# A change to a kernel

A Trainium2 kernel in raw Bass. Each change is traced through the code before it is run; then its result is given, and at the end why.

## The inputs

From the reference program:

~~~python
D_MODEL = 1024
BATCH = 1
SEQ = 256
DEPTH = 2
N_EVEN = (DEPTH + 1) // 2
N_ODD = DEPTH // 2
RMS_EPS = 1e-6
SSM_GROUP = 16
SSM_GROUPS = D_MODEL // SSM_GROUP
SSM_STATE = 64
SSM_CHUNK = 128
DT_MIN = 1e-3
DT_MAX = 1e-1
MLA_HEADS = 16
MLA_NOPE = 64
MLA_ROPE = 32
MLA_V = 64
MLA_QK = MLA_NOPE + MLA_ROPE
MLA_Q_RANK = 384
MLA_KV_RANK = 256
ROPE_THETA = 10000.0
Q_BLOCK = 128
FFN_DIM = 2816
N_EXPERTS = 8
TOP_K = 2
EXPERT_DIM = 1792
kernel_name = 'hybrid_s5_mla_moe_sandwich_adaln'
~~~

The reference program's inputs, by name, type and shape:

~~~text
x: float32 [1, 256, 1024]
c: float32 [1, 1024]
positions: int32 [1, 256]
norm_g: float32 [2, 4, 1024]
w_ada: float32 [2, 1024, 6144]
b_ada: float32 [2, 6144]
ssm_a_re: float32 [1, 64, 64]
ssm_a_im: float32 [1, 64, 64]
ssm_log_dt: float32 [1, 64]
ssm_b_re: float32 [1, 64, 64, 16]
ssm_b_im: float32 [1, 64, 64, 16]
ssm_c_re: float32 [1, 64, 16, 64]
ssm_c_im: float32 [1, 64, 16, 64]
ssm_d: float32 [1, 1024]
ssm_w_glu: float32 [1, 1024, 2048]
ffn_w_in: float32 [1, 1024, 5632]
ffn_w_out: float32 [1, 2816, 1024]
mla_w_in: float32 [1, 1024, 672]
mla_q_norm: float32 [1, 384]
mla_kv_norm: float32 [1, 256]
mla_w_uq: float32 [1, 384, 1536]
mla_w_ukv: float32 [1, 256, 2048]
mla_w_o: float32 [1, 1024, 1024]
moe_w_router: float32 [1, 1024, 8]
moe_b_router: float32 [1, 8]
moe_w_in: float32 [1, 8, 1024, 3584]
moe_w_out: float32 [1, 8, 1792, 1024]
~~~

## The kernel

This version passes the check below. Parts that the changes do not touch are left out, as marked.

~~~python
import math
from contextlib import ExitStack
import numpy as np
import concourse.bass as bass
from concourse import mybir
F32, F32R, I32, U32 = mybir.dt.float32, mybir.dt.float32r, mybir.dt.int32, mybir.dt.uint32
ALU, ACT, AX = mybir.AluOpType, mybir.ActivationFunctionType, mybir.AxisListType
P = 128
D = 1024
DT = D // P
SEQ = 256
TT = SEQ // P
EPS = 1e-6
NG, GH, NS, L = 64, 16, 64, 8
NJ = SEQ // L
GI = NG // 2
Y_ORDER = (0, 1, 4, 5, 2, 3, 6, 7)
FFN, NE, ED, FB = 2816, 8, 1792, 256
# ... lines 19 to 25 left out
NEG = -1e30
RING = 6
UNIT = 2048
NSEC = 12
# ... lines 30 to 35 left out
PI_SAFE = 3.1415925
def ADA_PER_STEP(t):
    return 2 if t else 4
def raw_stream():
    s = [("ada", n) for n in range(24)]
    w = iter(range(10 ** 6))
    s += [("w", next(w)) for _ in range(8)]
    ada = list(range(24, 48))
    for step in range(FSTEPS + 1):
        for _ in range(2 if step == 0 else 1 if step == FSTEPS else 3):
            s.append(("w", next(w)))
        if step < FSTEPS:
            for _ in range(ADA_PER_STEP(step)):
                s.append(("ada", ada.pop(0)))
    assert not ada
    n_rest = 12 + NE * MSTEPS * 3
    s += [("w", next(w)) for _ in range(n_rest)]
    return s
STREAM = raw_stream()
V_GLU = 0
V_FFN = 8
V_MLA = V_FFN + 3 * FSTEPS
V_MOE = V_MLA + 12
V_ALL = V_MOE + 3 * MSTEPS * NE
RAW_OF_ADA = {n: r for r, (k, n) in enumerate(STREAM) if k == "ada"}
RAW_OF_W = {n: r for r, (k, n) in enumerate(STREAM) if k == "w"}
def loads_of(kind, n):
    if kind == "ada" or V_MLA <= n < V_MOE:
        return 1
    if n < V_FFN:
        return 2
    m, steps = (n - V_FFN, FSTEPS) if n < V_MLA else (n - V_MOE, MSTEPS * NE)
    return 1 if m == 3 * steps - 1 or (m >= 2 and (m + 1) % 3 == 2) else 2
RAW_COUNT, _slots = [], [0] * RING
for _r, (_k, _n) in enumerate(STREAM):
    _slots[_r % RING] += 16 * loads_of(_k, _n)
    RAW_COUNT.append(_slots[_r % RING])
def program(nc, x_in, c_in, pos_in, norm_g, w_ada, b_ada, a_re, a_im, log_dt, b_re, b_im, c_re, c_im, d_in,
            w_glu, ffn_in, ffn_out, mla_in, q_norm, kv_norm, w_uq, w_ukv, w_o, w_router, b_router,
            moe_in, moe_out, out):
    ctx = ExitStack()
    with ctx:
        KB = 1024
        BASE = 16512
        def at(name, shape, kb, dtype=F32):
            return nc.alloc_sbuf_tensor_at(name, shape, dtype, offset=BASE + int(kb * KB))
        def sem(name):
            return ctx.enter_context(nc.semaphore(name))
        def scratch(name, shape):
            return nc.dram_tensor(name, shape, F32, kind="Internal").ap()
        RAW = at("raw", [P, RING, UNIT], 0)
        HI = at("w_hi", [P, RING, UNIT], 48, F32R)
        LO = at("w_lo", [P, RING, UNIT], 96, F32R)
        RTC = [at("s5_in_map_re", [P, GI, P], 48), at("s5_in_map_im", [P, GI, P], 96)]
        G = at("s5_g", [P, 2, GI, NJ], 56)
        M = at("s5_chunk_map", [P, NG, P], 64)
        S = at("s5_state", [P, 2, GI, NJ], 104)
        O = at("s5_out_map", [P, 2, GI, L + 1, GH], 112)
        TAB = at("s5_phase", [P, 2, GI, NJ], 148)
        XN0 = at("xn0", [P, TT, D], 156)
        U = at("s5_u", [P, NG, NJ], 156)
# ... lines 97 to 103 stand in the diff
        SHIFT = at("s5_shift", [P, 2, 3 * GH], 179)
        TURN = at("s5_turns", [P, 3, 8, GI], 112)
        YR = at("s5_y", [P, DT, L, NJ], 148)
        YT = at("y_t", [P, DT, SEQ], 56)
        BN = at("b_nat", [P, 2, GI, GH], 116)
        CN = at("c_nat", [P, 2, 4, 2, NS], 120)
        CT = at("c_t", [P, 2, GI, GH], 172)
        PW = at("a_pow", [P, 2, GI, L + 1], 176)
        PWR = at("a_pow_rev", [P, 2, GI, L], 132.5)
        SM = at("s5_small", [P, 36, GI], 134.5)
        ROWS = at("param_rows", [96, P], 139)
        AROWS = at("a_rows", [96, 2, NS], 139.5)
        LDT = at("ldt_rows", [96, 2], 140)
        AT = at("a_t", [P, 96], 140.5)
        X = at("x", [P, TT, D], 144)
        TOK = at("tok", [P, TT, D], 152)
        AH = at("act_hi", [P, DT, SEQ], 160, F32R)
        AL = at("act_lo", [P, DT, SEQ], 168, F32R)
        H32 = at("act_f32", [P, DT, SEQ], 176)
        JUNK = at("junk", [P, 2, D], 176)
        JUNK0 = at("junk0", [P, 2, D], 188)
        RES = at("res_tmp", [P, 4, 512], 176)
        SG = at("glu_sig", [P, 2, TT, FB], 184)
        GTH = at("gt_hi", [P, 4, SEQ], 184, F32R)
        GTL = at("gt_lo", [P, 4, SEQ], 188, F32R)
        FS = at("ffn_silu", [P, 4, SEQ], 176)
        FP = at("ffn_prod", [P, 4, SEQ], 180)
        GROW = at("gate_row", [P, D], 192)
        WIDE = at("ada_wide", [P, 2, 256], 196)
        MROW = at("mod_rows", [4, 2, 256], 198)
        BROW = at("bias_rows", [4, 2, 256], 200)
        NROW = at("norm_rows", [4, 2, 256], 202)
        Q = at("q_tok", [P, TT, H, QK], 144)
        PR = at("mla_proj", [P, TT, PROJ], 152)
        CQH = at("cq_hi", [P, 5, SEQ], 160, F32R)
        CQL = at("cq_lo", [P, 5, SEQ], 165, F32R)
        KF = at("k_tok", [P, TT, H, QK], 176)
        VV = at("v_tok", [P, TT, H, VD], 188)
        OTH = at("o_hi", [P, DT, SEQ], 160, F32R)
        OTL = at("o_lo", [P, DT, SEQ], 168, F32R)
        QKT = at("qk_t", [QK, 2, 2, SEQ], 156)
        PB = at("probs", [P, 2, 384], 196)
        PTB = at("probs_t", [P, 2, 384], 199)
        RTM = at("rope_tmp", [P, 4, H, HALF], 199)
        C32 = at("cq_f32", [P, 5, SEQ], 176)
        ROT = at("rope_ang", [P, 8, TT, HALF], 196)
        XEH = at("xe_hi", [P, 2, DT, P], 160, F32R)
        XEL = at("xe_lo", [P, 2, DT, P], 168, F32R)
        ONE = at("one_hot", [P, 2, TT, P], 176)
        HOT = at("hot_cols", [P, 2, 2, TT], 178)
        YACC = at("y_acc", [P, TT, D], 184)
        YSB = at("y_e", [P, D], 192)
        XE32 = at("xe_f32", [P, DT, P], 192)
        EGH = at("e_hi", [P, 2, 2, P], 196, F32R)
        EGL = at("e_lo", [P, 2, 2, P], 198, F32R)
        ESI = at("e_silu", [P, 2, FB], 200)
        EPR = at("e_prod", [P, 2, FB], 202)
        TRI = at("tri", [P, P], 196)
        ONES = at("ones", [P, P], 196.5)
        WR = at("w_router_sb", [P, DT, NE], 197)
        LGT = at("lg_t", [NE, SEQ], 197.5)
# ... lines 165 to 175 left out
        MOD = at("mod_t", [P, NSEC, DT], kc + .875)
        CS = at("rope_cs", [P, 2, TT, HALF], kc + 1.25)
        ST = at("stats", [P, 32], kc + 1.5)
# ... lines 179 to 183 left out
        PS = ctx.enter_context(nc.psum_tensor("ps", [P, 8, 512], F32))
# ... lines 185 to 197 left out
        WSL = at("slot_w", [P, 1], kc + 3.125 + .28125)
# ... lines 199 to 213 left out
        wide_ok, mrow_ok, mod_ps, mod_ok, gate_in, mask_ok = sems("wide_ok mrow_ok mod_ps mod_ok gate_in mask_ok")
        dch, ach, pch = sems("dve_chain act_chain pool_chain")
        dt_ok, tre_ok, ang_ok, fun_ok, bb_ok, shift_ok = sems("dt_ok tre_ok ang_ok fun_ok bb_ok shift_ok")
        rblk_ok, rt_ps, rt_ok, o_ok, strip_ps, strip_ok, m_zero, tab_ok = sems(
            "rblk_ok rt_ps rt_ok o_ok strip_ps strip_ok m_zero tab_ok")
        m_in = [sem(f"m_in{i}") for i in range(2)]
        n_ss, n_rt, n_tok, n_ps, n_f32, n_hi, n_lo = sems("n_ss n_rt n_tok n_ps n_f32 n_hi n_lo")
# ... lines 221 to 258 left out
        def step_piece(kind, s, w_in2, w_out2):
# ... lines 260 to 262 left out
            src = w_in2.rearrange("(k p) (g n) -> p k g n", p=P, g=2)
            return ("p (k g n) -> p k g n", dict(k=4, g=2),
                    src[:, 4 * half:4 * half + 4, :, s * FB:(s + 1) * FB])
# ... lines 266 to 313 left out
        def m_blocks(eng, part, rows):
            eng.wait_ge(m_zero, 4)
            eng.wait_ge(strip_ok, 2 * part + 2)
            for i in rows:
                for c4 in range(4):
                    p0 = 32 * c4 + GH * (c4 % 2)
                    eng.dma_start(M[GH * i:GH * (i + 1), 32 * part + c4:32 * part + 32:4, GH * i:P],
                                  STRIPS[part][p0:p0 + GH, :, :, 0:(L - i) * GH].rearrange("p x b n -> p (x b) n")).then_inc(m_in[part], 16)
        @block.sync
        def _(sp):
            r0 = 0
            for src in (norm_g.rearrange("l i (t p) -> (l i t) p", p=P), d_in.rearrange("(t p) -> t p", p=P),
                        c_in.rearrange("a (t p) -> (a t) p", p=P), q_norm.rearrange("(t p) -> t p", p=P),
                        kv_norm.rearrange("(t p) -> t p", p=P)):
                n = src.shape[0]
                sp.dma_start(ROWS[r0:r0 + n, :], src).then_inc(rows_in, 16)
                r0 += n
            sp.dma_start(XN0[:, :, :], x_in[0].rearrange("(t p) n -> p t n", p=P)).then_inc(x_ld, 16)
            def load(slot, n):
                form, dims, src = unit_source(n)
                dst = RAW[:, slot, 0:unit_width(n)]
                dst = dst.rearrange(form, **dims) if dims else dst
                for g in range(dims.get("g", 1)):
                    part = (dst[:, :, g, :], src[:, :, g, :]) if "g" in dims else (dst, src)
                    sp.dma_start(*part).then_inc(raw_in[slot], 16)
            looped = 6 * MSTEPS - 1
            for r, (kind, n) in enumerate(STREAM[:RAW_OF_W[V_MOE + looped]]):
# ... lines 341 to 343 left out
                if r in (RING + 15, RING + 18):
                    m_blocks(sp, (r - RING - 15) // 3, range(0, L, 2))
                slot = r % RING
                if kind == "ada":
                    s, kk = divmod(n, 4)
                    src = w_ada[s // 6, 2 * kk * P:2 * (kk + 1) * P, (s % 6) * D:(s % 6 + 1) * D]
                    sp.dma_start(RAW[:, slot, :].rearrange("p (k n) -> p k n", k=2),
                                 src.rearrange("(k p) n -> p k n", p=P)).then_inc(raw_in[slot], 16)
                else:
                    load(slot, n)
            with sp.Fori(1, NE // 2) as i:
                for m in range(-1, looped):
# ... lines 356 to 359 left out
                    if q < 2:
                        src = moe_in[bass.ds(i * 2 + j, 1), :, :].rearrange("o (k p) (g n) -> p (o k) g n", p=P, g=2)
                        dst = RAW[:, slot, :].rearrange("p (k g n) -> p k g n", k=4, g=2)
                        for g in range(2):
                            sp.dma_start(dst[:, :, g, :], src[:, 4 * q:4 * q + 4, g, s * FB:(s + 1) * FB])\
                                .then_inc(raw_in[slot], 16)
                    else:
                        src = moe_out[bass.ds(i * 2 + j, 1), s * FB:(s + 1) * FB, :].rearrange("o (k p) n -> p (o k) n", p=P)
                        sp.dma_start(RAW[:, slot, :].rearrange("p (k n) -> p k n", k=2), src).then_inc(raw_in[slot], 16)
# ... lines 369 to 385 left out
        def wait_section_free(eng, s):
            if s in GATES:
                eng.wait_ge(gate_out[GATES.index(s)], 16)
            else:
                eng.wait_ge(mod_ok, sum(1 for i in range(s + 1) if i not in GATES))
        @block.gpsimd
        def _(pool):
# ... lines 393 to 404 left out
            link_(pool.tensor_tensor(SHIFT[:, :, GH:2 * GH], blocks[:, 0, :, :], blocks[:, 1, :, :], ALU.add))
            link_(pool.tensor_tensor(SHIFT[:, :, GH:2 * GH], SHIFT[:, :, GH:2 * GH], blocks[:, 2, :, :], ALU.add))
            pool.tensor_tensor(SHIFT[:, :, GH:2 * GH], SHIFT[:, :, GH:2 * GH], blocks[:, 3, :, :], ALU.add).then_inc(shift_ok, 1)
# ... lines 408 to 461 left out
        def _(pe):
# ... lines 463 to 486 left out
            def ada(n):
# ... lines 488 to 491 left out
                if kk == 0 and s >= 2 and s not in (6, 7):
                    old = s - 2
                    pe.wait_ge(wide_ok, old + 1)
                    if old not in GATES:
                        pe.wait_ge(mod_ok, sum(1 for i in range(old + 1) if i not in GATES))
                for k in range(2):
                    for c4 in range(4):
                        last = mm(PS[32 * c4:32 * c4 + 32, ada_bank(s), 0:256], CB[:, 2 * kk + k, :],
                                  RAW[:, RAW_OF_ADA[n] % RING, k * D + c4 * 256:k * D + (c4 + 1) * 256],
                                  start=kk == 0 and k == 0, stop=kk == 3 and k == 1)
                last.then_inc(ada_used, 1)
            def mod_columns(s):
                pe.wait_ge(mrow_ok, s + 1)
                for half in range(2):
                    last = mm(PS[:, ada_bank(s), 256 + half:256 + half + 7:2], MROW[0:4, s % 2, half * P:(half + 1) * P],
                              IDENT[0:4, 0:4], start=True, stop=True)
                last.then_inc(mod_ps, 1)
            def r_round(r):
                for c in range(2):
                    n = 2 * r + c
                    pe.wait_ge(rblk_ok, n + 1)
                    if n >= 2:
                        pe.wait_ge(rt_ok, n - 1)
                    for q in range(4):
                        last = tr(PS[:, 6 + c, q * P:(q + 1) * P],
                                  RBLKS[r % 2][:, c, q, :, :].rearrange("p t h -> p (t h)"), IDENT[:, :])
                    last.then_inc(rt_ps, 1)
            def norm(m, src):
                pe.wait_ge(n_tok, TT * (m + 1))
                for r in range(4):
                    if r >= 2:
                        pe.wait_ge(n_f32, DT * m + 2 * (r - 1))
                    for dt in (2 * r, 2 * r + 1):
                        for tt in range(TT):
                            last = tr(PS[:, 6 + r % 2, (dt % 2) * SEQ + tt * P:(dt % 2) * SEQ + (tt + 1) * P],
                                      src[:, tt, dt * P:(dt + 1) * P], IDENT[:, :])
                    last.then_inc(n_ps, 1)
            def norm_0():
                pe.wait_ge(n_tok, TT)
                pe.wait_ge(ct_ok, 2)
                for dt in range(DT):
                    for tt in range(TT):
                        last = tr(PS[:, dt // 2, (dt % 2) * SEQ + tt * P:(dt % 2) * SEQ + (tt + 1) * P],
                                  XN0[:, tt, dt * P:(dt + 1) * P], IDENT[:, :])
                    if dt % 2:
                        last.then_inc(n_ps, 1)
            def shuffle_inputs():
                pe.wait_ge(n_f32, DT)
                pe.wait_ge(shift_ok, 1)
                for a in range(2):
                    for b in range(2):
                        for r in range(4):
                            for c4 in range(4):
                                last = mm(PS[32 * c4:32 * c4 + 32, r, a * SEQ:(a + 1) * SEQ].rearrange("p (d j) -> p d j", d=DT),
                                          SHIFT[32 * r:32 * r + 32, a, GH - GH * b:3 * GH - GH * b],
                                          UT[32 * r:32 * r + 32, :, 2 * c4 + b, :], start=b == 0, stop=b == 1)
                last.then_inc(u_ps, 1)
            def state_inputs(hf):
                for gi in range(16 * hf, 16 * hf + 16):
                    for c in range(2):
                        for g2 in range(2):
                            last = mm(PS[g2 * NS:(g2 + 1) * NS, 2 * c + hf, (gi % 16) * NJ:(gi % 16 + 1) * NJ],
# ... lines 554 to 560 stand in the diff
                    for c in range(2):
                        for g2 in range(2):
                            for c4 in range(4):
                                gi = 16 * part + 4 * gq + c4
                                half = slice(g2 * NS, (g2 + 1) * NS)
                                last = mm(PS[32 * c4:32 * c4 + 32, 6 + g2, gq * P:(gq + 1) * P],
                                          BB[half, c, gi - gi % 2:gi - gi % 2 + 2, :].rearrange("p g h -> p (g h)"),
                                          O[half, c, gi, 0:L, :].rearrange("p t h -> p (t h)"), start=c == 0, stop=c == 1)
                last.then_inc(strip_ps, 1)
            def y_tile(g):
                dt, gg = divmod(g, 8)
                c4 = gg // 2
                cols = PS[32 * c4:32 * c4 + 32, dt // 2, dt % 2 * SEQ:(dt % 2 + 1) * SEQ]
                return cols.rearrange("p (t a h) -> p a t h", t=L, a=2)[:, gg % 2, :, :]
            def outputs(hf):
                pe.wait_ge(s_ok, 2 * hf + 1)
                pe.wait_ge(m_zero, 4)
                for q in (hf, hf + 2):
                    for c4 in range(4):
                        mm(PS[32 * c4:32 * c4 + 32, q, :].rearrange("p (a n) -> p a n", a=16), M[96:P, 0, 0:32],
                           M[96:P, 0:16, 0:32], start=True, stop=False)
                pe.wait_ge(m_in[hf], 16 * 32)
                dts = (2 * hf, 2 * hf + 1)
                for dt in dts:
                    for a in range(2):
                        for g2 in range(2):
                            for c4 in range(4):
                                g = 8 * (dt + 4 * g2) + 2 * c4 + a
                                last = mm(y_tile(g), U[:, g, :], M[:, map_slot(g), :].rearrange("p (t h) -> p t h", t=L),
                                          start=False, stop=False)
                last.then_inc(y_ps, 1)
                pe.wait_ge(s_ok, 2 * hf + 2)
                for dt in dts:
                    for a in range(2):
                        for c in range(2):
                            for g2 in range(2):
                                for c4 in range(4):
                                    gi = 8 * dt + 2 * c4 + a
                                    half = slice(g2 * NS, (g2 + 1) * NS)
                                    last = mm(y_tile(g2 * GI + gi), S[half, c, gi, :],
                                              O[half, c, gi, 1:L + 1, :],
                                              start=False, stop=c == 1 and dt % 2 == 1 and a == 1)
                last.then_inc(y_ps, 1)
            r_round(0)
            ada(0)
            ada(1)
            c_rows()
            r_round(1)
            ada(2)
            ada(3)
            norm_0()
            r_round(2)
            ada(4)
            ada(5)
            r_round(3)
            ada(6)
            ada(7)
            r_round(4)
            r_round(5)
            mod_columns(0)
            mod_columns(1)
# ... lines 622 to 747 left out
            def head_transpose(h):
                if h >= 2:
                    pe.wait_ge(qk_sb, h - 1)
                for i, src in enumerate((Q, KF)):
                    for tt in range(TT):
                        last = tr(PS[0:QK, h % 2, (2 * i + tt) * P:(2 * i + tt + 1) * P], src[:, tt, h, :], IDENT[:, :])
# ... lines 754 to 799 left out
            pe.wait_ge(n_f32, 4 * DT)
# ... lines 801 to 946 left out
        def _(act):
# ... lines 948 to 952 left out
            def split_to(v_end):
                while done[0] < v_end:
                    v = done[0]
                    slot, w = v % RING, unit_width(v)
                    wait_raw(act, RAW_OF_W[v])
                    if v >= RING:
                        act.wait_ge(unit_used, v - RING + 1)
                    af(HI[:, slot, 0:w], RAW[:, RAW_OF_W[v] % RING, 0:w], cp).then_inc(hi_done, 1)
                    done[0] += 1
            act.dma_start(LDT[64:96, :], log_dt.rearrange("(x g) -> g x", x=2),
                          allow_slow_non_contiguous=True).then_inc(a_in, 16)
            for i, a in enumerate((a_re, a_im)):
                act.dma_start(AROWS[32 * i:32 * i + 32, :, :], a.rearrange("(x g) p -> g x p", x=2)).then_inc(a_in, 16)
            for c, cc in enumerate((c_re, c_im)):
                for x in range(2):
                    act.dma_start(CN[:, c, :, x, :], cc[x * GI:(x + 1) * GI, :, :]
                                  .rearrange("(k g) h p -> (g h) k p", k=4)).then_inc(cn_in, 16)
            act.wait_ge(at_ok, 1)
            af(SM[:, 0, :], AT[:, 64:96], ACT.Exp).then_inc(dt_ok, 1)
            act.wait_ge(tre_ok, 1)
            af(SM[:, 18, :], SM[:, 1, :], ACT.Exp)
            af(SM[:, 19, :], SM[:, 1, :], ACT.Tanh, scale=0.5)
            af(SM[:, 20, :], SM[:, 1, :], ACT.Exp, scale=float(L)).then_inc(fun_ok, 1)
            act.wait_ge(vec_ok, 1)
            af(ST[:, 24:32], VEC[:, 72:80], ACT.Silu).then_inc(cact_ok, 1)
            act.wait_ge(ang_ok, 1)
            af(SM[:, 13:18, :], SM[:, 3:8, :], ACT.Sin).then_inc(fun_ok, 1)
            act.wait_ge(ang_ok, 2)
            af(TURN[:, 0, :, :], TURN[:, 1, :, :], ACT.Sin).then_inc(fun_ok, 1)
            def norm_stats(m, src, junk):
                for tt in range(TT):
                    if m:
                        act.wait_ge(res_ok, (m - 1) * TT + tt + 1)
                    last = af(junk[:, tt, :], src[:, tt, :], ACT.Square, accum_out=ST[:, tt:tt + 1])
                last.then_inc(n_ss, 1)
                act.wait_ge(n_ss, m + 1)
                af(ST[:, 6:8], ST[:, 0:2], ACT.Sqrt, bias=EPSC[:, :], scale=1.0 / D).then_inc(n_rt, 1)
            def zero_map(k):
                af(M[:, 16 * k:16 * k + 16, :], IDENT[:, :].unsqueeze(1).broadcast_to([P, 16, P]), cp, scale=0.0).then_inc(m_zero, 1)
            act.wait_ge(ident_ok, 1)
            zero_map(0)
            zero_map(1)
            act.wait_ge(x_ld, 16)
            act.wait_ge(iota_ok, 1)
            norm_stats(0, XN0, JUNK0)
            def wide(s):
                act.wait_ge(ada_used, 4 * (s + 1))
                if s >= 2:
                    act.wait_ge(row_in[s % 2], 16 * (s // 2))
                af(WIDE[:, s % 2, :], PS[:, (4 if s < 6 else 6) + s % 2, 0:256], cp).then_inc(wide_ok, 1)
                act.wait_ge(wide_ok, s + 1)
                if s >= 2:
                    wait_section_free(act, s - 2)
                act.dma_start(MROW[:, s % 2, :], WIDE[0:P:32, s % 2, :]).then_inc(row_in[s % 2], 16)
            def rt_copy(n):
                act.wait_ge(rt_ps, n + 1)
                af(RTC[n % 2][:, 4 * (n // 2):4 * (n // 2) + 4, :].rearrange("p g s -> p (g s)"), PS[:, 6 + n % 2, :], cp)\
                    .then_inc(rt_ok, 1)
            def norm_hi(m):
                for dt in range(DT):
                    act.wait_ge(n_f32, DT * m + dt + 1)
                    af(AH[:, dt, :], H32[:, dt, :], cp).then_inc(n_hi, 1)
            def strip_copies(part):
                act.wait_ge(strip_ps, part + 1)
                for g2 in range(2):
                    af(STRIPS[part][:, g2, :, :].rearrange("p a n -> p (a n)"), PS[:, 6 + g2, :], cp).then_inc(strip_ok, 1)
            def gelus(n):
                dt = Y_ORDER[2 * n]
                act.wait_ge(yt_ok, 2 * n + 2)
                link_(af(H32[:, dt:dt + 2, :], YT[:, dt:dt + 2, :], ACT.Gelu_apprx_tanh))
                af(AH[:, dt:dt + 2, :], H32[:, dt:dt + 2, :], cp).then_inc(zh_ok, 1)
            for n in range(16):
                rt_copy(n)
                if n == 1:
                    for c in range(2):
                        act.wait_ge(ct_ps, c + 1)
                        af(CT[:, c, :, :].rearrange("p g h -> p (g h)"), PS[:, c, :], cp).then_inc(ct_ok, 1)
                if n == 3:
                    zero_map(2)
                if n == 5:
                    wide(0)
                if n == 7:
                    zero_map(3)
# ... lines 1036 to 1041 stand in the diff
                           PS[:, r, :].rearrange("p (a d j) -> p a d j", a=2, d=DT), cp).then_inc(u_ok, 1)
            wide(2)
            wide(3)
            strip_copies(0)
            m_blocks(act, 0, range(1, L, 2))
            wide(4)
            strip_copies(1)
            m_blocks(act, 1, range(1, L, 2))
            wide(5)
            act.wait_ge(v_ps, 2)
            split_to(1)
            af(ST[:, 20:21], EPSC[:, :], ACT.Gelu_apprx_tanh)
            for n in range(4):
                gelus(n)
            split_to(2)
            act.dma_start(X[:, :, :], x_in[0].rearrange("(t p) n -> p t n", p=P)).then_inc(x_ld, 16)
            split_to(6)
            for n in range(4):
                for tt in range(TT):
                    act.wait_ge(*((glu_mm, n + 1) if tt == 0 else (unit_used, 2 * n + 2)))
                    if n >= 2:
                        act.wait_ge(glu_ok, TT * (n - 1))
                    af(SG[:, n % 2, tt, :], PS[:, 2 * (n % 2) + tt, FB:], ACT.Sigmoid).then_inc(sig_ok, 1)
                split_to(min(8 + 2 * n, V_FFN + 4))
            split_to(V_FFN + 4)
            def sqrt_ahead(n):
                af(ST[:, 20 + n:21 + n], EPSC[:, :], ACT.Sqrt)
            def residual_stats(n, pieces):
                for i, src in enumerate(pieces):
                    last = af(RES[:, i, :], src, ACT.Square, accum_out=ST[:, 10 + i:11 + i])
                last.then_inc(r_ss, 1)
                act.wait_ge(r_sum, n + 1)
                af(ST[:, 16:18], ST[:, 14:16], ACT.Sqrt, bias=EPSC[:, :], scale=1.0 / D).then_inc(r_rt, 1)
            sqrt_ahead(1)
            act.wait_ge(glu_ok, 8)
            residual_stats(0, [TOK[:, i // 2, (i % 2) * 512:(i % 2 + 1) * 512] for i in range(4)])
            norm_stats(1, X, JUNK)
            norm_hi(1)
            act.wait_ge(n_lo, DT)
            for t in range(FSTEPS):
                va = V_FFN + 3 * t - (1 if t else 0)
                for ft in range(2):
                    f = 2 * t + ft
                    split_to(va + 4 + ft if t else V_FFN + 3 + ft)
                    act.wait_ge(*((unit_used, va + 2) if ft else (f_mm, t + 1)))
                    if f >= 4:
                        act.wait_ge(f_prod, f - 3)
                    af(FS[:, f % 4, :], PS[:, 4 + f % 2, 0:SEQ], ACT.Silu).then_inc(f_silu, 1)
                    if ft == 0 and t:
                        split_to(va + 5)
                    act.wait_ge(f_prod, f + 1)
                    if f >= 4:
                        act.wait_ge(unit_used, V_FFN + 3 * (t - 2) + 5)
                    af(GTH[:, f % 4, :], FP[:, f % 4, :], cp).then_inc(f_hi, 1)
                split_to(va + 6 if t else V_FFN + 5)
                if t % 2 == 0:
                    wide(6 + t // 2)
            sqrt_ahead(2)
            act.wait_ge(unit_used, V_MLA)
            residual_stats(1, [PS[:, i, :] for i in range(4)])
            norm_stats(2, X, JUNK)
            act.dma_start(scr_x.rearrange("(t p) n -> p t n", p=P), X[:, :, :]).then_inc(x_out, 16)
# ... lines 1104 to 1117 left out
            af(ST[:, 4:6], ST[:, 0:2], ACT.Sqrt, bias=EPSC[:, :], scale=1.0 / QR)
            af(ST[:, 6:8], ST[:, 2:4], ACT.Sqrt, bias=EPSC[:, :], scale=1.0 / KR).then_inc(p_rt, 1)
# ... lines 1120 to 1138 left out
            for i in range(H + 3):
# ... lines 1140 to 1145 left out
                if 0 <= h < H:
                    b = h % 2
                    act.wait_ge(s_max, h + 1)
                    for tt in range(TT):
                        pr = PB[:, b, 0:P] if tt == 0 else PB[:, b, P:]
                        last = af(pr, pr, ACT.Exp, bias=ST[:, 4 + 2 * b + tt:5 + 2 * b + tt], scale=SCALE,
# ... lines 1152 to 1173 left out
            def gather_columns(e, b, r, first=False):
# ... lines 1175 to 1177 left out
                for q in range(4):
                    scale, shift = MOD[:, 10, 4 * r + q:4 * r + q + 1], MOD[:, 9, 4 * r + q:4 * r + q + 1]
                    af(XE32[:, 4 * r + q, :], PS[:, 7, q * P:(q + 1) * P], ACT.Identity, bias=shift, scale=scale)\
# ... lines 1181 to 1184 left out
            def weighted_rows(e, b, first, last_expert):
# ... lines 1186 to 1190 left out
                af(YSB[:, :], PS[:, 2 * b:2 * b + 2, :].rearrange("p a n -> p (a n)"), cp,
                   scale=WSL[:, 0:1]).then_inc(ysb_ok, 1)
# ... lines 1193 to 1259 left out
        def _(dve):
# ... lines 1261 to 1264 left out
            tt_, ts_, stt = v_.tensor_tensor, v_.tensor_scalar, v_.scalar_tensor_tensor
# ... lines 1266 to 1274 left out
            def cmul(out, x, y, t):
# ... lines 1276 to 1280 left out
                ins = tt_(out[1], out[1], t[1], ALU.add)
                return ins
            def reduce_angle(r, x, k, quarter):
                link_(ts_(k, x, INV_2PI, quarter, ALU.mult, ALU.add))
                link_(ts_(k, k, ROUND, None, ALU.add))
                link_(ts_(k, k, -ROUND, None, ALU.add))
                link_(stt(out=r, in0=k, scalar=-TWO_PI_1, in1=x, op0=ALU.mult, op1=ALU.add))
                link_(stt(out=r, in0=k, scalar=-TWO_PI_2, in1=r, op0=ALU.mult, op1=ALU.add))
                link_(stt(out=r, in0=k, scalar=-TWO_PI_3, in1=r, op0=ALU.mult, op1=ALU.add))
                if quarter:
                    link_(ts_(r, r, math.pi / 2, None, ALU.add))
                return ts_(r, r, PI_SAFE, -PI_SAFE, ALU.min, ALU.max)
# ... lines 1293 to 1304 left out
            link_(tt_(sm(24), sm(24), sm(25), ALU.add))
# ... lines 1306 to 1309 left out
            for i, f in enumerate((1.0, 0.5, float(L), 1.0, float(L))):
                last = ts_(sm(8 + i), sm(2), f, None, ALU.mult)
# ... lines 1312 to 1314 left out
            for k in range(4):
                last = ts_(TURN[:, 0, k, :], sm(2), float(2 * L << k), None, ALU.mult)
# ... lines 1317 to 1327 left out
            link_(ts_(sm(25), sm(18), 1.0, None, ALU.add))
# ... lines 1329 to 1331 left out
            link_(stt(out=sm(25), in0=sm(26), scalar=-2.0, in1=sm(25), op0=ALU.mult, op1=ALU.add))
# ... lines 1333 to 1336 left out
            tt_(sm(27), sm(27), sm(28), ALU.add)
# ... lines 1338 to 1348 left out
            for t in range(L):
                last = v_.tensor_copy(PWR[:, :, :, t], PW[:, 0:2, :, L - 1 - t])
# ... lines 1351 to 1356 left out
            def r_block(r):
# ... lines 1358 to 1362 left out
                sh = [P, 4, L, GH]
# ... lines 1364 to 1366 left out
                t = [RTMP[:, i, :].rearrange("p (g t h) -> p g t h", g=4, t=L) for i in range(2)]
# ... lines 1368 to 1372 left out
                tt_(o[1], o[1], t[1], ALU.add).then_inc(rblk_ok, 1)
            def mod_rows(s):
                dve.wait_ge(row_in[s % 2], 16 * (s // 2 + 1))
                dve.wait_ge(bias_in[s % 2], 32 * (s // 2 + 1))
                rows = MROW[:, s % 2, :]
                if s in GATES:
                    link_(tt_(rows, rows, BROW[:, s % 2, :], ALU.add))
                    tt_(rows, rows, NROW[:, s % 2, :], ALU.mult).then_inc(mrow_ok, 1)
                else:
                    tt_(rows, rows, BROW[:, s % 2, :], ALU.add).then_inc(mrow_ok, 1)
            def mod_columns(s):
                bank = (4 if s < 6 else 6) + s % 2
                n = sum(1 for i in range(s + 1) if i not in GATES)
                dve.wait_ge(mod_ps, n)
                src = PS[:, bank, 256:256 + DT]
                l, kind = divmod(s, 6)
                if kind in (1, 4):
                    w = VEC[:, (4 * l + (0 if kind == 1 else 2)) * DT:(4 * l + (0 if kind == 1 else 2) + 1) * DT]
                    stt(out=MOD[:, s, :], in0=src, scalar=1.0, in1=w, op0=ALU.add, op1=ALU.mult).then_inc(mod_ok, 1)
                else:
                    v_.tensor_copy(MOD[:, s, :], src).then_inc(mod_ok, 1)
            def norm_rows(m, src, dst):
                dve.wait_ge(n_rt, m + 1)
                link_(v_.reciprocal(ST[:, 8:10], ST[:, 6:8]))
                for tt in range(TT):
                    ts_(dst[:, tt, :], src[:, tt, :], ST[:, 8 + tt:9 + tt], None, ALU.mult).then_inc(n_tok, 1)
            def columns(m, dt):
                s = 6 * (m // 2) + 3 * (m % 2)
                return MOD[:, s + 1, dt:dt + 1], MOD[:, s, dt:dt + 1]
            def norm_columns(m, split=True):
                dve.wait_ge(mod_ok, 2 * (m + 1))
                for dt in range(DT):
                    dve.wait_ge(n_ps, 4 * m + dt // 2 + 1)
                    a, b = columns(m, dt)
                    ts_(H32[:, dt, :], PS[:, 6 + (dt // 2) % 2, (dt % 2) * SEQ:(dt % 2 + 1) * SEQ], a, b, ALU.mult, ALU.add)\
                        .then_inc(n_f32, 1)
                    if split and dt >= 2:
                        norm_lo(m, dt - 2)
                if split:
                    norm_lo(m, DT - 2)
                    norm_lo(m, DT - 1)
            def norm_lo(m, dt):
                dve.wait_ge(n_hi, DT * (m - 1) + dt + 1)
                tt_(AL[:, dt, :], H32[:, dt, :], AH[:, dt, :].bitcast(F32), ALU.subtract).then_inc(n_lo, 1)
            def o_part(q):
                if q is None:
                    lags, sh, g = slice(L, L + 1), [P, GI, 1, GH], slice(0, GI)
                else:
                    lags, sh, g = slice(0, L), [P, 4, L, GH], slice(4 * q, 4 * q + 4)
                cr, ci = [CT[:, c, g, :].unsqueeze(2).broadcast_to(sh) for c in range(2)]
                pr, pi = [PW[:, c, g, lags].unsqueeze(3).broadcast_to(sh) for c in range(2)]
                dst = [O[:, c, g, lags, :] for c in range(2)]
                t0, t1 = [RTMP[:, c, :].rearrange("p (g t h) -> p g t h", g=sh[1], t=sh[2]) for c in range(2)]
                tt_(dst[0], cr, pr, ALU.mult)
                tt_(dst[1], ci, pr, ALU.mult)
                tt_(t0, ci, pi, ALU.mult)
                link_(tt_(t1, cr, pi, ALU.mult))
                tt_(dst[0], dst[0], t0, ALU.subtract)
                return stt(out=dst[1], in0=dst[1], scalar=-1.0, in1=t1, op0=ALU.mult, op1=ALU.subtract)
            r_block(0)
            norm_rows(0, XN0, XN0)
            for r in range(1, 6):
                r_block(r)
            mod_rows(0)
# ... lines 1437 to 1448 stand in the diff
            v_.memset(TAB[:, 0, :, 0:1], 1.0)
            link_(v_.memset(TAB[:, 1, :, 0:1], 0.0))
            dve.wait_ge(fun_ok, 3)
            for k in range(5):
                m = 1 << k
                z = [TURN[:, 0, 3 + k, :], TURN[:, 0, k - 1, :]] if k else [sm(17), sm(15)]
                y = [a.unsqueeze(2).broadcast_to([P, GI, m]) for a in z]
                link_(cmul([TAB[:, c, :, m:2 * m] for c in range(2)], [TAB[:, c, :, 0:m] for c in range(2)], y, tmp(m)))
            v_.memset(R8T[:, :, 0:1], 0.0)
            v_.tensor_copy(R8T[:, :, 1:], sm(20).unsqueeze(2).broadcast_to([P, GI, NJ - 1])).then_inc(tab_ok, 1)
            dve.wait_ge(tab_ok, 1)
            dve.wait_ge(ct_ok, 2)
            dve.wait_ge(rt_ps, 16)
            for n, q in enumerate([*range(GI // 4), None]):
                o_part(q).then_inc(o_ok, 1)
                dve.wait_ge(o_ok, n + 1)
                if n == 4:
                    mod_rows(2)
                    mod_rows(3)
                if n == 5:
                    mod_columns(3)
            flat = lambda a: a.rearrange("p g j -> p (g j)")
            dve.wait_ge(v_ps, 2)
            link_(v_.memset(S[:, :, :, 0:1], 0.0))
            for hf in range(2):
                g = slice(16 * hf, 16 * hf + 16)
                cos, sin, t, r8 = TAB[:, 0, g, :], TAB[:, 1, g, :], TMP[:, g, :], R8T[:, g, :]
                vr, vi = [PS[:, 2 * c + hf, :].rearrange("p (g j) -> p g j", j=NJ) for c in range(2)]
                gr, gim = [G[:, c, g, :] for c in range(2)]
                tt_(gr, vr, cos, ALU.mult)
                link_(tt_(t, vi, sin, ALU.mult))
                tt_(gim, vi, cos, ALU.mult)
                link_(tt_(gr, gr, t, ALU.add))
                tt_(t, vr, sin, ALU.mult).then_inc(s_ok, 1)
                dve.wait_ge(s_ok, 2 * hf + 1)
                link_(tt_(gim, gim, t, ALU.subtract))
                for a in (gr, gim):
                    last = v_.tensor_tensor_scan(flat(a), flat(r8), flat(a), 0.0, ALU.mult, ALU.add)
                link_(last)
                sr, si = [S[:, c, g, 1:] for c in range(2)]
                g0, g1 = [a[:, :, 0:NJ - 1] for a in (gr, gim)]
                cos, sin, t = [a[:, :, 0:NJ - 1] for a in (cos, sin, t)]
                tt_(sr, g0, cos, ALU.mult)
                link_(tt_(t, g1, sin, ALU.mult))
                tt_(si, g1, cos, ALU.mult)
                link_(tt_(sr, sr, t, ALU.subtract))
                link_(tt_(t, g0, sin, ALU.mult))
                tt_(si, si, t, ALU.add).then_inc(s_ok, 1)
            def skip_term(hf):
                for k, q in enumerate((hf, hf + 2)):
                    src = PS[:, q, :]
                    v_.transpose(YR[:, 2 * q:2 * q + 2, :, :].rearrange("p d t j -> p (d t j)"), src).then_inc(yr_ok, 1)
                for k, q in enumerate((hf, hf + 2)):
                    dve.wait_ge(yr_ok, 2 * hf + k + 1)
                    for dt in (2 * q, 2 * q + 1):
                        stt(out=YT[:, dt, :].rearrange("p (j t) -> p t j", t=L), in0=UT[:, dt, :, :], scalar=VEC[:, 64 + dt:65 + dt],
                            in1=YR[:, dt, :, :], op0=ALU.mult, op1=ALU.add).then_inc(yt_ok, 1)
            def z_lo(n):
                dt = Y_ORDER[2 * n]
                dve.wait_ge(zh_ok, n + 1)
                tt_(AL[:, dt:dt + 2, :], H32[:, dt:dt + 2, :], AH[:, dt:dt + 2, :].bitcast(F32), ALU.subtract).then_inc(zl_ok, 2)
# ... lines 1510 to 1528 left out
            def residual(n, pieces):
                dve.wait_ge(r_ss, n + 1)
                tt_(ST[:, 14:16], ST[:, 10:14:2], ST[:, 11:14:2], ALU.add).then_inc(r_sum, 1)
# ... lines 1532 to 1534 left out
                for i, src in enumerate(pieces):
                    last = stt(out=RES[:, i, :], in0=src, scalar=ST[:, 18 + i // 2:19 + i // 2],
                               in1=GROW[:, (i % 2) * 512:(i % 2 + 1) * 512], op0=ALU.mult, op1=ALU.mult)
                link_(last)
                for i in range(4):
                    x = X[:, i // 2, (i % 2) * 512:(i % 2 + 1) * 512]
                    last = tt_(x, x, RES[:, i, :], ALU.add)
# ... lines 1542 to 1574 left out
            for tt in range(TT):
                last = ts_(ROT[:, 0, tt, :], INVF[:, :], POSF[:, tt:tt + 1], None, ALU.mult)
# ... lines 1577 to 1581 left out
            for tt in range(TT):
                q, kv = PR[:, tt, 0:QR], PR[:, tt, QR:QR + KR]
                ts_(q, q, ST[:, 8 + tt:9 + tt], None, ALU.mult)
                ts_(kv, kv, ST[:, 10 + tt:11 + tt], None, ALU.mult).then_inc(p_nrm, 1)
            for i in range(5):
                dve.wait_ge(p_ps, min(i - i % 2 + 2, 5))
                ts_(C32[:, i, :], PS[:, (6, 7, 5)[i // 2], (i % 2) * SEQ:(i % 2 + 1) * SEQ], VEC[:, 80 + i:81 + i], None,
# ... lines 1589 to 1595 left out
            def rotate(dst, src, tt, n):
                sh = [P, n, HALF]
                cos, sin = [CS[:, i, tt, :].unsqueeze(1).broadcast_to(sh) for i in range(2)]
                x1, x2 = src[:, :, 0:HALF], src[:, :, HALF:]
# ... lines 1600 to 1605 left out
                return tt_(dst[:, :, HALF:], r[2], r[3], ALU.add)
# ... lines 1607 to 1627 left out
            for i in range(H + 3):
                h = i - 2
                if 0 <= h < H:
# ... lines 1631 to 1633 left out
                    ts_(PB[:, b, 0:P], PB[:, b, 0:P], ST[:, 16 + 2 * b:17 + 2 * b], None, ALU.mult)
                    ts_(PB[:, b, P:], PB[:, b, P:], ST[:, 17 + 2 * b:18 + 2 * b], None, ALU.mult).then_inc(pn_ok, 1)
                h = i - 1
                if 0 <= h < H:
# ... lines 1638 to 1641 left out
                    for tt in range(TT):
                        c0, c1 = (0, P) if tt == 0 else (P, 3 * P)
                        last = v_.tensor_tensor_reduce(
                            out=PB[:, b, c0:c1], in0=PS[:, 2 + b, c0:c1], in1=MASK[:, P if tt == 0 else 0:],
                            scale=1.0, scalar=3 * NEG, op0=ALU.add, op1=ALU.max, accum_out=ST[:, 12 + 2 * b + tt:13 + 2 * b + tt])
                    link_(last)
                    ts_(ST[:, 4 + 2 * b:6 + 2 * b], ST[:, 12 + 2 * b:14 + 2 * b], -SCALE, None, ALU.mult).then_inc(s_max, 1)
# ... lines 1649 to 1653 left out
            def one_hot(e, b, first=False):
# ... lines 1655 to 1661 left out
                for tt in range(TT):
                    last = ts_(ONE[:, b, tt, :], IOTA[:, :], HOT[:, b, 0, tt:tt + 1], None, ALU.is_equal)
# ... lines 1664 to 1672 left out
            tt_(LG[:, :, :], PS[:, 5, 0:TT * NE].rearrange("p (t e) -> p t e", t=TT),
                BRT[:, :].unsqueeze(1).broadcast_to([P, TT, NE]), ALU.add)
# ... lines 1675 to 1684 left out
            link_(ts_(WT[:, 2, :], WT[:, 1, :], 1.0, None, ALU.add))
            link_(v_.reciprocal(WT[:, 2, :], WT[:, 2, :]))
            link_(tt_(WT[:, 3, :], WT[:, 1, :], WT[:, 2, :], ALU.mult))
            for tt in range(TT):
                for i in range(2):
                    last = ts_(SEL[:, i, tt, :], IOTA[:, 0:NE], IF[:, tt, i:i + 1], None, ALU.is_equal)
            link_(last)
            tt_(MSK[:, :, :], SEL[:, 0, :, :], SEL[:, 1, :, :], ALU.add).then_inc(msk_ok, 1)
            for tt in range(TT):
                last = ts_(COMB[:, tt, :], SEL[:, 0, tt, :], WT[:, 2, tt:tt + 1], None, ALU.mult)
            link_(last)
            for tt in range(TT):
                last = stt(out=COMBP[:, tt, :], in0=SEL[:, 1, tt, :], scalar=WT[:, 3, tt:tt + 1], in1=COMB[:, tt, :],
                           op0=ALU.mult, op1=ALU.add)
            link_(last)
            link_(ts_(SEL[:, 0, :, :], MSK[:, :, :], -1e4, 1e4, ALU.mult, ALU.add))
            dve.wait_ge(pos_ps, 1)
            link_(tt_(SLOT[:, :, :], SEL[:, 0, :, :], PS[:, 4, 0:TT * NE].rearrange("p (t e) -> p t e", t=TT), ALU.add))
# ... lines 1703 to 1707 left out
            def add_piece(e, i, first, bank=7):
# ... lines 1709 to 1713 left out
                else:
                    tt_(dst, dst, PS[:, bank, :], ALU.add).then_inc(acc_ok, 1)
# ... lines 1716 to 1761 left out
            def second_pass(e, k):
                for tt in range(TT):
                    ts_(VC[:, 0, tt:tt + 1], SLOT[:, tt, bass.ds(e, 1)], -float(P), None, ALU.add)
# ... lines 1765 to 1767 left out
                for tt in range(TT):
                    last = ts_(VH[:, 0, tt, :], IOTA[:, :], VC[:, 0, tt:tt + 1], None, ALU.is_equal)
                last.then_inc(v_hot, 1)
                dve.wait_ge(v_hot, k * 3 + 2)
                for tt in range(TT):
                    last = ts_(VH[:, 1, tt, :], VH[:, 0, tt, :], VC[:, 1, tt:tt + 1], None, ALU.mult)
# ... lines 1774 to 1776 left out
                for dt in range(DT):
                    a, b = columns(3, dt)
                    last = ts_(VX[:, dt, :], PS[:, 6 + dt // 4, (dt % 4) * P:(dt % 4 + 1) * P], a, b, ALU.mult, ALU.add)
# ... lines 1780 to 1787 left out
                for i in range(4):
                    dst = YACC[:, i // 2, (i % 2) * 512:(i % 2 + 1) * 512]
                    last = tt_(dst, dst, PS[:, 2 + i, :], ALU.add)
# ... lines 1791 to 1813 left out
~~~

## The check

Each version is built for the chip and then run in the instruction-level simulator with its race detector on. The run must end, and the outputs must be finite and agree with the reference within bounds. A version can fail by a data race, a semaphore race, a deadlock, NaN or inf, wrong values, a read of memory that it has not written, or a refusal by the build. The simulator fills memory that was never written with NaN and refuses most reads of bytes that still belong to an earlier tile.

## Change 1, to the kernel above

~~~diff
--- before.py
+++ after.py
@@ -97,7 +97,7 @@
         RTMP = at("s5_rtmp", [P, 2, 512], 164)
         R8T = at("s5_r8", [P, GI, NJ], 168)
         TMP = at("s5_tmp", [P, GI, NJ], 172)
-        STRIPS = [at("s5_strip_a", [P, 2, 4, P], 180), at("s5_strip_b", [P, 2, 4, P], 176)]
+        STRIPS = [at("s5_strip_a", [P, 2, 4, P], 180), at("s5_strip_b", [P, 2, 4, P], 143)]
         RBLKS = [at("s5_rblk_a", [P, 2, 4, L, GH], 180), at("s5_rblk_b", [P, 2, 4, L, GH], 143)]
         BB = at("s5_bb", [P, 2, GI, GH], 184)
         UT = at("u_t", [P, DT, L, NJ], 188)
@@ -554,7 +554,7 @@
                                       RTC[c][:, gi, g2 * NS:(g2 + 1) * NS], U[:, g2 * GI + gi, :], start=True, stop=True)
                 last.then_inc(v_ps, 1)
             def strips(part):
-                pe.wait_ge(o_ok, (4, 9)[part])
+                pe.wait_ge(o_ok, (4, 8)[part])
                 if part:
                     pe.wait_ge(strip_ok, 2)
                 for gq in range(4):
@@ -1036,6 +1036,11 @@
                 if n == 9:
                     wide(1)
                 if n == 11:
+                    act.wait_ge(mod_ok, 2)
+                    for dt in range(DT):
+                        act.wait_ge(n_ps, dt // 2 + 1)
+                        af(UT[:, dt, :, :], PS[:, dt // 2, (dt % 2) * SEQ:(dt % 2 + 1) * SEQ].rearrange("p (j t) -> p t j", t=L),
+                           ACT.Identity, bias=MOD[:, 0, dt:dt + 1], scale=MOD[:, 1, dt:dt + 1]).then_inc(n_f32, 1)
                     act.wait_ge(u_ps, 1)
                     for r in range(4):
                         af(U[:, :, :].rearrange("p (d g) j -> p g d j", g=8)[:, 2 * r:2 * r + 2, :, :],
@@ -1437,12 +1442,6 @@
             mod_rows(1)
             mod_columns(0)
             mod_columns(1)
-            dve.wait_ge(mod_ok, 2)
-            for dt in range(DT):
-                dve.wait_ge(n_ps, dt // 2 + 1)
-                a, b = columns(0, dt)
-                src = PS[:, dt // 2, (dt % 2) * SEQ:(dt % 2 + 1) * SEQ].rearrange("p (j t) -> p t j", t=L)
-                ts_(UT[:, dt, :, :], src, a, b, ALU.mult, ALU.add).then_inc(n_f32, 1)
             for r in range(6, 8):
                 r_block(r)
             dve.wait_ge(rblk_ok, 16)
~~~

### Trace

1. The diff, in order.
- `STRIPS[1]` moves from KiB 176 to KiB 143, shape `[P, 2, 4, P]`.
- `strips(part)` on PE waits `o_ok` 8 where it waited 9 for part 1; it writes PSUM banks 6 and 7 and reads `BB` and `O`.
- ACT, at `n == 11`: new wait `mod_ok >= 2`, then eight Identity activations from banks 0 to 3 to `UT`, with waits on `n_ps`, operands `MOD[:, 0/1, dt]`, and increments of `n_f32`.
- DVE: the matching eight `ts_` operations go, with their `mod_ok` and `n_ps` waits.

2. The affine on ACT. For `dt=0` it waits `n_ps >= 1` and reads bank 0 columns 0 to 255; `dt=3` waits 2 and reads bank 1 columns 256 to 511; `dt=7` waits 4 and reads bank 3. Old form: `src * a + b`, with `columns(0, dt)` giving `MOD[:, 1]` and `MOD[:, 0]`. New form: `scale=MOD[:, 1]`, `bias=MOD[:, 0]`. The Trainium skill's ScalarE page gives `func(scale * in + bias)` with `[128,1]` pointer operands, and PSUM reads are legal. The values agree.

3. Who orders `MOD` and `UT`? Both `MOD` sections are written by `mod_columns(0)` and `(1)` on DVE, each incrementing `mod_ok`, and ACT waits for 2. `UT` occupies 188 to 196, the bytes of `JUNK0`. ACT wrote `JUNK0` and then waited on `n_ss`, whose increment is on the second Square; the queue is strict FIFO, and the first one precedes it. PE waits `n_f32 >= 8` before `shuffle_inputs` reads `UT` and overwrites banks 0 to 3. This closes for both buffer and banks. DVE later reads `UT` in `skip_term`, on results PE forms after `u_ps` and ACT's `u_ok`.

4. Can ACT stall for ever at `n == 11`? It has done `rt_copy(0..11)`, so `rt_ok` is 12. It needs `mod_ok` 2. DVE reaches `mod_columns(1)` after `r_block(0..5)`, that is `rblk_ok` 12, plus `mod_rows(0), mod_rows(1)`. Those need `row_in` from `wide(0)` at `n == 5` and `wide(1)` at `n == 9`, both already issued. PE's `mod_columns(0)` and `(1)` follow `r_round(5)`, whose last wait is `rt_ok >= 10`, met by `rt_copy(9)`. `n_ps` 4 comes from `norm_0`, which needs `ct_ok` 2 from `n == 1`, and `n_tok` 2. No cycle is visible. ACT waited here for `u_ps` before, which itself depended on the same facts.

5. Does the removed DVE block take away an order that a later DVE write needs? After it DVE runs `r_block(6)` and `(7)`, writing `RBLKS` at 180 and 143 and `RTMP` at 164 to 168. `XN0` ends at 164, so PE's reads of `XN0` in `norm_0` are not touched. DVE still waits `rt_ps >= 16` and `ct_ok >= 2` before `O`. `n_f32` is raised to 8 by ACT, and DVE's next increments of it belong to `norm_columns(1)`, far behind PE's read of 8. No fault appears in this hunk.

6. The new strip address. Size: 2 × 4 × 128 × 4 B = 4096 B, so `STRIPS[1]` covers 143 to 147 KiB. `RBLKS[1]` has the same bytes; its last PE read ends before `rt_ps` 16, which DVE awaits before `o_part`, and strips come after `o_ok`. That neighbour closes. What else covers those bytes?

7. `O = at("s5_out_map", [P, 2, GI, L + 1, GH], 112)`: 2 × 32 × 9 × 16 × 4 = 36864 B = 36 KiB, so 112 to 148. The strip lies inside it. Plane `c=1` starts at 112 + 18 = 130 KiB, one `gi` takes 9 × 64 = 576 B. KiB 143 is 13312 B into the plane, `gi` 23 at byte 64; KiB 147 is 17408 B, `gi` 30 at byte 128. So the strip covers `O[:, 1, 23..30]` in whole or part.

8. Is `O` dead by `strip_copies(1)`? PE's `strips(1)` has read lags 0 to 7 of `gi` 16 to 31, but `outputs(hf)` later reads `O[half, c, gi, 1:L + 1, :]` for `gi = 8 * dt + 2 * c4 + a`. With `hf=1`, `dt=3`, that is `gi` 24 to 31, `c=1` included. `outputs(1)` first waits `m_in[1] >= 512`, whose DMAs follow `strip_ok` 4, so it reads after the overwrite. Those eight maps hold strip values where `S` needs output maps: the imaginary state term is wrong for `gi` 24 to 30, and for `gi` 23 with `hf=1, dt=2`.

9. The lowered wait. `o_part` calls give `o_ok` 1 to 8 for `q` 0 to 7, and the ninth is `o_part(None)`: `lags = slice(L, L + 1)`, all `gi`, both planes. In plane 1 it writes bytes 512 to 575 of every `gi`, and again in its final `stt`. For `gi=24` that is byte 24 × 576 + 512 = 14336 of the plane, KiB 144, inside `STRIPS[1]`. With `o_ok >= 8`, PE runs `strips(1)`, raises `strip_ps` to 2, and ACT's `strip_copies(1)` waits only for that before writing 143 to 147. The ninth DVE part may be in progress at that time.

10. Does something else order them? On ACT, `wide(4)` stands before: it waits `ada_used`, `row_in`, and section 2 being free, which goes back to DVE's `mod_rows(2)` at `n == 4`. `wide(5)`, tied to `mod_columns(3)` at `n == 5`, is behind the strip copy. PE's own wait `strip_ok >= 2` comes from ACT. None reaches `o_ok` 9. The PE calls around `strips(1)` are in left-out lines; a wait on `s_ok` before it would order the pair, but no printed line shows it, and `strips` itself held the 9.

11. Weighing. The affine move closes. The strip relocation puts ACT writes onto live `O`: an unordered write against DVE's ninth part, and, even when timing is kind, overwritten maps that `outputs(1)` reads. The race detector stops the run at the former before final outputs are compared; the overwritten maps are the second candidate. The forecast is a data race on `O` and `STRIPS[1]`.

Verdict before the run: it fails with a data race (chance of passing: 3 in 100).

### Result

The version failed with a data race.

~~~text
RaceCondition: Single-core race (core 0)
WRITE(s5_strip_b_65) without proper synchronization with prior op WRITE(s5_out_map_57) which is DVE instruction #245, but this WRITE is only synchronized with DVE instructions through #239.
Prior Instruction I-9539 : DVE TensorScalarPtr out=[dt.float32@s5_out_map_57_set+4736:[[9216, 128], [144, 32], [1, 16]]] in=[dt.float32@s5_out_map_57_set+4736:[[9216, 128], [144, 32], [1, 16]], -1, dt.float32@s5_rtmp_61_set+512:[[1024, 128], [1, 512]]] op0=AluOpType.mult reverse0=False op1=AluOpType.subtract reverse1=False apply_transpose=False is_tensor_scalar_addr=False is_scalar_tensor_tensor=True is_tensor_tensor_scan=False negate_second_output=False  update:S[o_ok]++1
Current Instruction I-7408 : ACT Activation wait:S[strip_ps]>=2 out=[dt.float32@s5_strip_b_65_set:[[1024, 128], [1, 512]]] in=[dt.float32@ps_set+3072:[[4096, 128], [1, 512]], 0, 1, 0] func=ActivationFunctionType.Copy  update:S[strip_ok]++1
~~~

## Trying a fix

Steps 7 to 10 found it: ACT I-7408, `s5_strip_b` behind `strip_ps` 2, meets I-9539, DVE #245, the ninth `o_part` at element 4736. Wait 9 at KiB 143 would still destroy live `O`; KiB 176 overlaps `PW`, which that part reads, so both lines must return.

~~~diff
--- before.py
+++ after.py
@@ -98,5 +98,5 @@
         R8T = at("s5_r8", [P, GI, NJ], 168)
         TMP = at("s5_tmp", [P, GI, NJ], 172)
-        STRIPS = [at("s5_strip_a", [P, 2, 4, P], 180), at("s5_strip_b", [P, 2, 4, P], 143)]
+        STRIPS = [at("s5_strip_a", [P, 2, 4, P], 180), at("s5_strip_b", [P, 2, 4, P], 176)]
         RBLKS = [at("s5_rblk_a", [P, 2, 4, L, GH], 180), at("s5_rblk_b", [P, 2, 4, L, GH], 143)]
         BB = at("s5_bb", [P, 2, GI, GH], 184)
@@ -555,5 +555,5 @@
                 last.then_inc(v_ps, 1)
             def strips(part):
-                pe.wait_ge(o_ok, (4, 8)[part])
+                pe.wait_ge(o_ok, (4, 9)[part])
                 if part:
                     pe.wait_ge(strip_ok, 2)
~~~

The strip leaves `O`, and `o_ok` 9 puts its write after the last read of `PW`. The affine stays on ACT. Its risk is an unordered use of `UT` that the first race hid; a stall at `n == 11` is none, since `wide(1)`, `r_round(5)` and `norm_0` come before without needing it, and PE's `n_f32` wait carries the order through `y_ps` towards `skip_term`, likely by left-out waits. A pass is expected. Chance of passing: 90 in 100.

The patched version passed the check.

The pass confirms that the reported race is gone and shows no further fault; the patched version was not run on a chip. The patch cures the fault and keeps the affine on ACT. It gives up the new strip address and the overlap of PE's `strips(1)` with the ninth `o_part`. "both lines must return" is too strong for the wait: ACT could wait for `o_ok` 9 before `strip_copies(1)`. No run tested either hunk alone. The forecast's "likely by left-out waits" is a guess.

## Why change 1 failed

The rule is from the code: a buffer placed over another may be written only where every access to the same bytes of the old one is complete. Before the change, address 176 kept the strip off `O`, and PE's wait for 9 kept ACT's copy behind the last read of `PW`.

A chip would be harmed. The Trainium skill's architecture page says engines run in parallel and synchronize only through semaphores, and the code overwrites live maps on any schedule.

The trace in hindsight. Step 9 decided it, on the overlap found in step 7.

Step 10 rested on left-out lines, among them the PE calls around `strips(1)` and the definition of `GATES`. The message settles its doubt, since ACT was synchronized only through #239. Step 8's second fault, maps overwritten before `outputs(1)` reads them, was not reached by the failing run; the patched version does not have it, its strip being at 176. That version keeps the affine on ACT, which agrees with steps 2 to 5 as far as the check goes.

To carry over. When a fixed-address buffer moves, or a wait that guards one is lowered, compute the byte range against every other buffer, small ones such as `PW` included, then find the last write and last read of each overlapped buffer and the semaphore value that covers them.
